# A change to a kernel

A Trainium2 kernel in raw Bass. Each change is traced through the code before it is run; then its result is given, and at the end why.

## The inputs

From the reference program:

~~~python
D_MODEL = 1024
BATCH = 1
SEQ = 256
DEPTH = 2
N_BRANCH = 4
HEAD_DIM = 64
BRANCH_WIDTH = D_MODEL // N_BRANCH
N_HEADS = BRANCH_WIDTH // HEAD_DIM
NORM_EPS = 1e-6
RW_DECAY_LORA = 64
RW_AAA_LORA = 64
RW_GATE_LORA = 128
RW_DECAY_SCALE = 0.606531
RW_LN_EPS = 64e-5
SB_BLOCK = 128
RET_CHUNK = 128
RET_GN_EPS = 1e-5
ROPE_BASE = 10000.0
CONV_WIDTH = 31
CONV_LN_EPS = 1e-5
D_FF = 2816
N_EXPERTS = 8
TOP_K = 2
D_FF_EXPERT = 1408
MOE_BLOCK = 256
RW_IN = 3 * BRANCH_WIDTH + RW_DECAY_LORA + RW_AAA_LORA + RW_GATE_LORA
SB_IN = 3 * BRANCH_WIDTH
RET_IN = 4 * BRANCH_WIDTH
CONV_IN = 2 * BRANCH_WIDTH
N_IN = RW_IN + SB_IN + RET_IN + CONV_IN
MIX_SPLITS = [RW_IN, RW_IN + SB_IN, RW_IN + SB_IN + RET_IN]
RW_SPLITS = [BRANCH_WIDTH, 2 * BRANCH_WIDTH, 3 * BRANCH_WIDTH,
             3 * BRANCH_WIDTH + RW_DECAY_LORA, 3 * BRANCH_WIDTH + RW_DECAY_LORA + RW_AAA_LORA]
RMS_EPS = 1e-6
ROPE_THETA = 500000.0
SSD_HEAD_DIM = 64
SSD_D_INNER = D_MODEL
SSD_GROUPS = 4
def setup_inputs(seed=0):
    out = dict(first_inputs(seed))
    for name, value in second_inputs(seed + 1).items():
        if name != "x":
            out[name + "_2"] = value
    return out
def setup_inputs(seed=0):
    import zlib
    import numpy as np
    out = dict(_drawn_inputs(seed))
    spreads = {}
    factors = {'rw_k_k': 3.319,
     'rw_ln_b': 8.0,
     'sb_q_norm': 2.706,
     'conv_b': 6.321,
     'conv_ln_b': 8.0,
     'even_conv_b_2': 6.727,
     'even_q_norm_2': 8.0,
     'even_k_norm_2': 8.0,
     'odd_norm_w_2': 6.285,
     'odd_q_norm_2': 8.0,
     'odd_k_norm_2': 8.0}
    for name, (base, spread) in spreads.items():
        noise = np.random.default_rng([zlib.crc32(name.encode()), seed]).standard_normal(out[name].shape)
        drawn = base * np.exp(spread * noise) if base else spread * noise
        out[name] = jnp.asarray(drawn.astype(out[name].dtype))
    for name, factor in factors.items():
        out[name] = (out[name] * factor).astype(out[name].dtype)
    return out
~~~

## The kernel

This version passes the check below. Parts that the changes do not touch are left out, as marked.

~~~python
import concourse.bass as bass
from concourse import mybir
from contextlib import ExitStack
from collections import namedtuple
import numpy as np
F = mybir.dt.float32
U32 = mybir.dt.uint32
I32 = mybir.dt.int32
R = mybir.dt.float32r
ALU = mybir.AluOpType
ACT = mybir.ActivationFunctionType
AX = mybir.AxisListType
T = 256
# ... lines 14 to 30 left out
CONSTS = {
# ... lines 32 to 34 left out
    "c2": [("pp", 128), ("cp", 256), ("sp", 256), ("dil", 768), ("ssd", 256), ("cpe", 256), ("spe", 256), ("ca", 256), ("place", 256)],
# ... lines 36 to 42 left out
def consts():
# ... lines 44 to 53 left out
    for key, half, width in (("pr", 32, 64), ("pp", 8, 16)):
# ... lines 55 to 59 left out
        put(key, m)
# ... lines 61 to 64 left out
    put("sr", np.tile(np.sin(ang), (4, 1)))
# ... lines 66 to 69 left out
    s[0:16] = np.tile(np.sin(ang), (2, 1))
    put("cp", np.tile(c, (2, 1)))
    put("sp", np.tile(s, (2, 1)))
    put("cpe", np.tile(c[:, PLACE], (2, 1)))
    put("spe", np.tile(s[:, PLACE], (2, 1)))
# ... lines 75 to 127 left out
MUL, ADD, SUB, MAX, MIN = ALU.mult, ALU.add, ALU.subtract, ALU.max, ALU.min
Load = namedtuple("Load", "src kt n turn place")
def piece_by_piece(w):
    fixed, experts = [], []
    for piece in loads(w)[0]:
        if piece.turn is None:
            fixed.append(piece.src[None])
        elif piece.turn == 0:
# ... lines 136 to 147 left out
def loads(w):
    out, at = [], {}
    def piece(name, j, src):
        at[name, j] = len(out)
        out.append(Load(src, src.shape[0] // 128, src.shape[1], None, sum(z.turn is None for z in out)))
    def expert_piece(name, j, W, r0, r1, c0, c1, turn):
        at[name, j] = len(out)
        out.append(Load(W[:, r0:r1, c0:c1], (r1 - r0) // 128, c1 - c0, turn, sum(z.turn == turn for z in out)))
# ... lines 156 to 171 left out
    def up(name, w1, w3, j, nt):
        for k, W in ((1, w1), (3, w3)):
            piece(f"{name}.{k}", j, W[:, 256 * j:min(256 * j + 256, 128 * nt)])
# ... lines 175 to 217 left out
    def up(self, engine, *name):
        self.count[engine] += 1
        if name:
            assert name not in self.table, name
            self.table[name] = engine, self.count[engine]
        return self.sems[engine], 1
    def on(self, *name):
        engine, value = ("PE", 1) if self.known is None else self.known[name]
        return self.sems[engine], value
# ... lines 227 to 229 left out
    def then_inc(self, sem, n):
        return self
    def wait_ge(self, sem, n):
        return self
# ... lines 234 to 237 left out
def build(nc, w, shapes, cst, par, xT, outT):
    ctx = ExitStack()
    with ctx:
# ... lines 241 to 266 left out
        sems = {"PE": sem("tensor_done"), "V": sem("vector_done"), "A": sem("scalar_done"), "G": sem("gpsimd_done")}
        counts = [Counts(sems)]
        def up(engine, *name):
            return counts[0].up(engine, *name)
        def on(*name):
            return counts[0].on(*name)
# ... lines 273 to 291 left out
        def c(k, p=128, p0=0):
            g, o, n = where[k]
            return CT[g][p0:p0 + p, o:o + n]
        def pc(k, j=0, p0=0, p1=128):
            o, n = poff[k]
            return P_[p0:p1, o + j:o + j + 1]
# ... lines 298 to 312 left out
        def mm(e, out, l, r, start):
            return e.matmul(out, l, r, start=start, stop=True, skip_group_check=True)
# ... lines 315 to 323 left out
        def stt(e, out, a, s, b, o0, o1):
            return e.scalar_tensor_tensor(out=out, in0=a, scalar=s, in1=b, op0=o0, op1=o1)
# ... lines 326 to 338 left out
            e.tensor_tensor(a, a, x, MUL).then_inc(*up("V"))
# ... lines 340 to 344 left out
            e.tensor_tensor(a, a, x, MUL).then_inc(*up("V"))
# ... lines 346 to 349 left out
        def sums(e, cols_, tiles):
            for i in range(2):
                for j, s_ in enumerate(tiles):
                    last = mm(e, cols_[:, i, j, :], s_[:, 128 * i:128 * i + 128], c("blk")[:, 0:65:64], True)
            return last
        def spread(e, b, rs, js):
            for q, j in enumerate(js):
                for i in range(2):
                    for h in range(2):
                        last = mm(e, b[64 * h:64 * h + 64, T * q + 128 * i:T * q + 128 * i + 128],
                                  rs[:, i, j, h:h + 1].broadcast_to([128, 64]), ident, True)
            return last
# ... lines 362 to 433 left out
        def x_done(n, j):
            return ("spread", 7, j) if n == 4 else ("added", n, j)
# ... lines 436 to 443 left out
            e.tensor_tensor(SQ[:, 0:2, :], SQ[:, 0:2, :], SQ[:, 2 * j:2 * j + 2, :], ADD).then_inc(*up("V", "joined", n, j))
# ... lines 445 to 490 left out
        def gain_act(e, n, j):
# ... lines 492 to 495 left out
            for k in (2 * j, 2 * j + 1):
                copy(e, H[0][:, k, :], X[:, k, :], scale=pc(NORM_KEY[n], k)).then_inc(*(up("A", "gained hi", n, j) if k % 2 else up("A")))
        def gain_dve(e, n, j):
            e.wait_ge(*on("gained hi", n, j))
            for k in (2 * j, 2 * j + 1):
                stt(e, H[1][:, k, :], X[:, k, :], pc(NORM_KEY[n], k), H[0][:, k, :].bitcast(F), MUL, SUB).then_inc(
# ... lines 502 to 515 left out
        def norm_dve(e, n, tmp):
            e.wait_ge(*on("wide", n))
            for j in range(8):
                stt(e, tmp[:, j, :], X[:, j, :], pc(NORM_KEY[n], j), WIDE, MUL, MUL).then_inc(*up("V", "normed", n, j))
# ... lines 520 to 524 left out
            e.tensor_tensor(H[1][:, k:k + 2, :], tmp[:, k:k + 2, :], H[0][:, k:k + 2, :].bitcast(F), SUB).then_inc(*up("V", "H lo", n, k))
# ... lines 526 to 601 left out
                column_tile(e, p, bank_of(u), H, 1).then_inc(*up("PE", "used", p))
# ... lines 603 to 718 left out
                e.tensor_tensor(BP[i][1], BV[i], BP[i][0].bitcast(F), SUB).then_inc(*up("V", "branch lo", l, i))
# ... lines 720 to 749 left out
                e.tensor_tensor(Mo, Mo, v, ADD).then_inc(*up("V", "merged", l, n))
# ... lines 751 to 757 left out
        def stick_pe(e, l):
# ... lines 759 to 763 left out
            e.wait_ge(*on("stick factors", l))
            spread(e, bA, r, (0, 1)).then_inc(*up("PE", "stick spread q", l))
            spread(e, bB, r, (2, 3)).then_inc(*up("PE", "stick spread k", l))
# ... lines 767 to 788 left out
        def stick_dve(e, l):
# ... lines 790 to 794 left out
            root(e, x, r, a).then_inc(*up("V", "stick factors", l))
            yield
            e.wait_ge(*on("stick spread q", l))
            for i in range(2):
                stt(e, sq_qk[:, i, :], sq_qk[:, i, :], pc(f"sq{l}"), two(bA)[:, i, :], MUL, MUL).then_inc(*up("V"))
            e.wait_ge(*now("V"))
            ts(e, sq_qk[:, 0:2, :], sq_qk[:, 0:2, :], 0.125, None, MUL).then_inc(*up("V"))
            e.wait_ge(*on("stick spread k", l))
            for i in range(2):
                stt(e, sq_qk[:, 2 + i, :], sq_qk[:, 2 + i, :], pc(f"sk{l}"), two(bB)[:, i, :], MUL, MUL).then_inc(
# ... lines 805 to 843 left out
        def conf_pe(e, l):
# ... lines 845 to 865 left out
            for i in (0, 2):
# ... lines 867 to 871 left out
                last.then_inc(*up("PE", "turned", l, i))
# ... lines 873 to 890 left out
        def head_norm_pe(e, key, y, d, rs, b, b2):
            e.wait_ge(*on("heads", *key))
            for i in range(2):
                last = mm(e, b[:, T * i:T * i + T], c("blk"), y[:, i, :], True)
            last.then_inc(*up("PE", "heads mean", *key))
            yield
            e.wait_ge(*on("heads squares", *key))
            sums(e, table(b2, 2), [d[:, i, :] for i in range(2)]).then_inc(*up("PE", "heads var", *key))
            yield
            e.wait_ge(*on("heads root", *key))
            spread(e, b, factor_view(rs, 2), (0, 1)).then_inc(*up("PE", "heads wide", *key))
            yield
        def head_norm_dve(e, key, y, d, rs, b, b2, eps):
            e.wait_ge(*on("heads mean", *key))
            stt(e, y, two(b), -1.0 / 64, y, MUL, ADD).then_inc(*up("V"))
            e.wait_ge(*now("V"))
            e.tensor_tensor(d, y, y, MUL).then_inc(*up("V", "heads squares", *key))
            yield
            x, r, a = (z[:, 0:8] for z in rs)
            e.wait_ge(*on("heads var", *key))
            ts(e, x, b2[:, 0:8], 1.0 / 64, eps, MUL, ADD).then_inc(*up("V"))
            e.wait_ge(*now("V"))
            root(e, x, r, a).then_inc(*up("V", "heads root", *key))
            yield
            e.wait_ge(*on("heads wide", *key))
            e.tensor_tensor(y, y, two(b), MUL).then_inc(*up("V"))
        def conf_dve(e, l):
# ... lines 918 to 924 left out
            e.tensor_tensor(c_up[:, :, 30:286], acc, d, MUL).then_inc(*up("V"))
            e.wait_ge(*now("V"))
            for i in range(2):
                ts(e, acc[:, i, :], c_up[:, i, 0:T], P_[:, o + 31 * i:o + 31 * i + 1], pc(f"cb{l}", i), MUL, ADD).then_inc(*up("V"))
            for j in range(1, 31):
                for i in range(2):
                    e.wait_ge(sems["V"], now("V")[1] - 1)
# ... lines 932 to 938 left out
            e.tensor_tensor(d, acc, acc, MUL).then_inc(*up("V", "conv squares", l))
# ... lines 940 to 947 left out
            e.tensor_tensor(acc, acc, b[:, 0:T].unsqueeze(1).broadcast_to([128, 2, T]), MUL).then_inc(*up("V"))
            e.wait_ge(*now("V"))
            for i in range(2):
                ts(e, acc[:, i, :], acc[:, i, :], pc(f"cw{l}", i), pc(f"cl{l}", i), MUL, ADD).then_inc(*up("V", "conv affine", l, i))
# ... lines 952 to 956 left out
            for i in (0, 2):
# ... lines 958 to 961 left out
                e.wait_ge(*on("turned", l, i))
                e.tensor_tensor(r_t2, two(bb), bc("sr"), MUL).then_inc(*up("V"))
                e.wait_ge(*now("V"))
                e.tensor_tensor(s_, r_tm, r_t2, ADD).then_inc(*up("V", "rotated", l, i))
# ... lines 966 to 972 left out
                e.tensor_tensor(u[:, 0:256], b2[:, 0:256], dk, MUL).then_inc(*up("V"))
                e.tensor_tensor(u[:, 256:384], b2[:, 256:384], dk[:, 0:128], MUL).then_inc(*up("V", "ret masked", l, h))
# ... lines 975 to 979 left out
            for i in range(2):
                ts(e, y[:, i, :], y[:, i, :], pc(f"gn{l}", i), None, MUL).then_inc(*up("V"))
# ... lines 982 to 1010 left out
        def rwkv_pe(e, l):
# ... lines 1012 to 1036 left out
            spread(e, b6, factor_view(rt3, 2), (0, 1)).then_inc(*up("PE", "kk wide", l))
# ... lines 1038 to 1043 left out
            for n, (s_, b) in enumerate(((v, b6), (sig, b7), (aa, b6))):
# ... lines 1045 to 1051 left out
                last.then_inc(*up("PE", "turned tokens", l, n))
# ... lines 1053 to 1125 left out
        def rwkv_act(e, l):
# ... lines 1127 to 1155 left out
            for n in range(3):
                e.wait_ge(*on("turned tokens", l, n))
# ... lines 1158 to 1182 left out
        def rwkv_dve(e, l):
# ... lines 1184 to 1189 left out
            e.tensor_tensor(rd[:, 6:8, :], pz[:, 6:8, 0:T], pz[:, 6:8, 1:T + 1], SUB).then_inc(*up("V"))
            e.wait_ge(*now("V"))
            for i in (6, 7):
                stt(e, rp[:, i, :], rd[:, i, :], pc(f"mu{l}", i), pz[:, i, 1:T + 1], MUL, ADD).then_inc(
# ... lines 1194 to 1196 left out
            e.tensor_tensor(rd[:, 0:6, :], pz[:, 0:6, 0:T], pz[:, 0:6, 1:T + 1], SUB).then_inc(*up("V"))
# ... lines 1198 to 1200 left out
            for i in range(6):
                stt(e, rp[:, i, :], rd[:, i, :], pc(f"mu{l}", i), pz[:, i, 1:T + 1], MUL, ADD).then_inc(
# ... lines 1203 to 1212 left out
            for i in range(2):
                ts(e, kk[:, i, :], k[:, i, :], pc(f"kk{l}", i), None, MUL).then_inc(*up("V"))
            e.wait_ge(*now("V"))
            e.wait_ge(*on("lora g", l))
            e.tensor_tensor(rtmp, kk, kk, MUL).then_inc(*up("V", "kk squares", l))
            e.wait_ge(*on("Pi", l))
            e.tensor_tensor(cum, cum, sig, SUB).then_inc(*up("V", "decay before", l))
# ... lines 1220 to 1226 left out
            for i in range(2):
                ts(e, rtmp[:, i, :], aa[:, i, :], pc(f"ka{l}", i), om[:, i:i + 1], MUL, ADD).then_inc(*up("V"))
            e.wait_ge(*now("V"))
            e.tensor_tensor(k, k, rtmp, MUL).then_inc(*up("V"))
# ... lines 1231 to 1233 left out
            e.tensor_tensor(kk, kk, two(b6), MUL).then_inc(*up("V"))
            e.wait_ge(*now("V"))
            e.tensor_tensor(be, kk, aa, MUL).then_inc(*up("V"))
            e.wait_ge(*now("V"))
            e.tensor_tensor(be, be, Pi, MUL).then_inc(*up("V", "beta", l))
            e.tensor_tensor(ka, k, Pi, MUL).then_inc(*up("V", "kappa", l))
            for i in range(2):
                stt(e, rtmp[:, i, :], r[:, i, :], pc(f"rk{l}", i), k[:, i, :], MUL, MUL).then_inc(
# ... lines 1242 to 1244 left out
                e.tensor_tensor(AR[:, i, :, 0, :], ch(kk)[:, i], ch(Pm)[:, i], MUL).then_inc(*up("V"))
                e.tensor_tensor(AR[:, i, :, 1, :], ch(r)[:, i], ch(Pp)[:, i], MUL).then_inc(*up("V", "AR", l, i))
            yield
            e.wait_ge(*on("bonus sums", l))
            e.tensor_tensor(bon, two(b7), v, MUL).then_inc(*up("V", "bon", l))
# ... lines 1250 to 1262 left out
                    e.tensor_copy(Ym8[HALVES[q]], eye).then_inc(*up("V"))
                    e.tensor_copy(Xm[HALVES[q]], eye).then_inc(*(up("V", "eye", l) if q else up("V")))
# ... lines 1265 to 1271 left out
                    e.tensor_tensor(Am, m3(Gm)[:, :, 0:64], msk, MUL).then_inc(*up("V", "level mask", l, lv + 1))
                e.wait_ge(*on("X product", l, lv))
                e.tensor_tensor(Xm, Xm, eight(bx), SUB).then_inc(*up("V"))
                e.wait_ge(*on("Y product", l, lv))
                e.tensor_tensor(Ym8, Ym8, eight(by), SUB).then_inc(*up("V", "Y", l, lv))
# ... lines 1277 to 1283 left out
                    e.tensor_tensor(W, W, b6[hs, 0:256], SUB).then_inc(*up("V", "W", l, q))
# ... lines 1285 to 1290 left out
                        e.tensor_tensor(St, St, ps, ADD).then_inc(*up("V"))
# ... lines 1292 to 1299 left out
            for i in range(2):
                ts(e, cum[:, i, :], cum[:, i, :], pc(f"lw{l}", i), pc(f"lb{l}", i), MUL, ADD).then_inc(*up("V"))
            e.wait_ge(*now("V"))
            e.tensor_tensor(cum, cum, bon, ADD).then_inc(*up("V"))
            e.wait_ge(*now("V"))
            e.tensor_tensor(cum, cum, gg, MUL).then_inc(*up("V", "branch", l, 0))
# ... lines 1306 to 1486 left out
        def down_pe(e, name, part, j, nt, first, banks=B[4:8]):
# ... lines 1488 to 1492 left out
            def products(k, d):
                return mm3(e, banks[d // 2][:, T * (d % 2):T * (d % 2) + T], cut(wv, lambda z: z[:, k - 2 * j, 128 * d:128 * d + 128]),
                           part(k), first and k == 0 and d % 2 == 0)
# ... lines 1496 to 1551 left out
            e.tensor_tensor(hid[1][:, 2 * j:2 * j + m, :], v, hid[0][:, 2 * j:2 * j + m, :].bitcast(F), SUB).then_inc(*up("V", "hid lo", name, j))
        def add_X(e, n, j, value, ready):
            e.wait_ge(*ready)
            e.tensor_tensor(X[:, 2 * j:2 * j + 2, :], X[:, 2 * j:2 * j + 2, :], value, ADD).then_inc(*up("V", "added", n, j))
# ... lines 1556 to 1622 left out
        def turn_jobs(p):
            out = {i: [] for i in range(18)}
            if p:
                for s in range(SETS[p - 1]):
                    out[s if p < 8 else 4].append(("turn", p - 1, 2, s))
                for f, i in enumerate((7, 8, 9, 9) if p == 8 else (8, 9, 11, 12)):
                    out[i].append(("scatter", p - 1, f))
            if p < 8:
                for s in range(SETS[p]):
                    out[9 + s if p else 10 + s].append(("turn", p, 0, s))
                    out[14 + s].append(("turn", p, 1, s))
# ... lines 1634 to 1639 left out
        def job_bank(job):
            return B[6] if job[0] == "turn" or job[0] == "scatter" and job[1] == 7 and job[2] % 2 else B[7]
        def job_end(job):
            return {"turn": "hid lo", "scatter": "spread", "gather": "slot lo", "place": "PT"}[job[0]], *job[1:]
# ... lines 1644 to 1671 left out
        def tokens_pe(e, j):
            for i in range(2):
                for k in (2 * j, 2 * j + 1):
                    last = e.transpose(TOKEN_BANK[i][j // 2][:, 128 * (k % 4):128 * (k % 4) + 128], X[:, k, 128 * i:128 * i + 128], ident)
                last.then_inc(*(up("PE", "tokens turned", i, j // 2) if j % 2 else up("PE")))
# ... lines 1677 to 1687 left out
            e.tensor_copy(m_lg, B[5][:, 0:16].rearrange("p (i e) -> p i e", i=2)).then_inc(*up("V"))
# ... lines 1689 to 1695 left out
            e.tensor_copy(m_fx, m_idx).then_inc(*up("V"))
# ... lines 1697 to 1701 left out
            e.tensor_tensor(m_sel, m_s1, m_s2, ADD).then_inc(*up("V", "selected"))
            norm_factor(e, 3)
            e.tensor_tensor(m_gs[:, :, 0:1], m_mx[:, :, 1:2], m_mx[:, :, 0:1], SUB).then_inc(*up("V"))
            e.wait_ge(*now("V"))
            e.tensor_tensor(m_gs[:, :, 0:1], m_gs[:, :, 0:1], rt2[1][:, 0:2].unsqueeze(2), MUL).then_inc(*up("V", "logit gap"))
# ... lines 1707 to 1709 left out
            e.tensor_tensor(m_v, B[5][:, 16:32].rearrange("p (i e) -> p i e", i=2), m_sel, MUL).then_inc(*up("V"))
# ... lines 1711 to 1718 left out
            e.tensor_tensor(m_d, m_d, m_ovf, MUL).then_inc(*up("V"))
            e.wait_ge(*now("V"))
            e.tensor_tensor(m_q, m_q, m_d, ADD).then_inc(*up("V"))
# ... lines 1722 to 1727 left out
            e.tensor_reduce(m_who, m_ids, AX.X, ADD).then_inc(*up("V"))
            e.wait_ge(*now("V"))
            e.tensor_copy(m_int, m_who).then_inc(*up("V", "experts known"))
# ... lines 1731 to 1733 left out
            e.tensor_tensor(m_prod, src.unsqueeze(2).broadcast_to([128, 2, 8, 8]), wide, MUL).then_inc(*up("V"))
            e.wait_ge(*now("V"))
            e.tensor_reduce(dst, m_prod, AX.X, ADD).then_inc(*up("V"))
# ... lines 1737 to 1743 left out
            e.tensor_tensor(m_gs[:, :, 2:3], m_gs[:, :, 0:1], m_gs[:, :, 1:2], MUL).then_inc(*up("V"))
            e.tensor_tensor(m_gt, m_s1, m_gs[:, :, 1:2].broadcast_to([128, 2, 8]), MUL).then_inc(*up("V"))
            e.wait_ge(*now("V"))
            e.tensor_tensor(m_s2, m_s2, m_gs[:, :, 2:3].broadcast_to([128, 2, 8]), MUL).then_inc(*up("V"))
            e.wait_ge(*now("V"))
            e.tensor_tensor(m_gt, m_gt, m_s2, ADD).then_inc(*up("V"))
# ... lines 1750 to 1752 left out
        def places_dve(e, g):
            if g >= 2:
                e.wait_ge(*on("gathered", g - 2, 3))
                p = GROUPS[g - 2][-1]
                e.wait_ge(*on("P turned", p, SETS[p] - 1))
# ... lines 1758 to 1762 left out
        def place_pe(e, p, s, b):
# ... lines 1764 to 1770 left out
            last.then_inc(*up("PE", "P turned", p, s))
        def place_act(e, p, s, b):
            e.wait_ge(*on("P turned", p, s))
# ... lines 1774 to 1786 left out
        def gather_act(e, g, jj, b):
            n_ = PLACES[g]
            e.wait_ge(*on("gathered", g, jj))
            for q in range(2):
                copy(e, m_H[g % 2][0][:, 2 * jj + q, 0:n_], b[:, T * q:T * q + n_], scale=pc("nf1", 2 * jj + q)).then_inc(
                    *(up("A", "slot hi", g, jj) if q else up("A")))
        def gather_dve(e, g, jj, b):
            n_ = PLACES[g]
            e.wait_ge(*on("slot hi", g, jj))
            for q in range(2):
                stt(e, m_H[g % 2][1][:, 2 * jj + q, 0:n_], b[:, T * q:T * q + n_], pc("nf1", 2 * jj + q),
                    m_H[g % 2][0][:, 2 * jj + q, 0:n_].bitcast(F), MUL, SUB).then_inc(*(up("V", "slot lo", g, jj) if q else up("V")))
        def turn_hidden_pe(e, p, ch, s, b):
# ... lines 1800 to 1803 left out
            last.then_inc(*up("PE", "hidden turned", t))
        def turn_hidden_act(e, p, ch, s, b):
            m = CHUNKS[ch][1] // 128
            e.wait_ge(*on("hidden turned", unit[p, ch, s]))
# ... lines 1808 to 1821 left out
        def scatter_dve(e, p, f, b):
            xf = X[:, 2 * f:2 * f + 2, :]
            e.wait_ge(*on("scattered", p, f))
            e.wait_ge(*(on("spread", p - 1, f) if p else on("added", 3, f)))
            e.tensor_tensor(xf, xf, two(b), ADD).then_inc(*up("V", "spread", p, f))
# ... lines 1827 to 1863 left out
        def moe_pe(e):
# ... lines 1865 to 1874 left out
            for p in range(9):
                jobs = turn_jobs(p)
                for i in range(18):
# ... lines 1878 to 1882 left out
                    for job in jobs[i] if (p, i) != (8, 9) else ():
                        e.wait_ge(*on(*JOB_BEFORE[job]))
                        do = {"turn": turn_hidden_pe, "scatter": scatter_pe, "gather": gather_pe, "place": place_pe}[job[0]]
# ... lines 1886 to 1890 left out
        def moe_act(e):
            e.wait_ge(*on("logit gap"))
            exp(e, m_gs[:, :, 0:1], m_gs[:, :, 0:1]).then_inc(*up("A", "gap exp"))
            for h in range(2):
                for i in range(2):
                    e.wait_ge(*on("tokens turned", i, h))
# ... lines 1897 to 1903 left out
            for p in range(9):
                jobs = turn_jobs(p)
                for i in range(18):
                    piece = turn_piece(p, i)
                    if piece is not None:
# ... lines 1909 to 1913 left out
                        if piece[0] == "xu":
                            _, ch, k, h = piece[1]
                            for s in range(SETS[p] if k == h == 1 else 0):
                                t, width = unit[p, ch, s], CHUNKS[ch][1]
                                e.wait_ge(*on(*up_done(p, ch, 1, s)))
                                if t >= 2:
                                    e.wait_ge(*on("hidden turned", t - 2))
# ... lines 1921 to 1927 left out
                    for job in jobs[i]:
                        if job[0] == "turn":
# ... lines 1930 to 1940 left out
        def moe_dve(e):
# ... lines 1942 to 1946 left out
                    e.wait_ge(*on("token hi", i, h))
                    stt(e, m_tok[1][:, i, 512 * h:512 * h + 512], TOKEN_BANK[i][h][:, :], rt2[1][:, i:i + 1],
                        m_tok[0][:, i, 512 * h:512 * h + 512].bitcast(F), MUL, SUB).then_inc(*up("V", "token lo", i, h))
            gates_dve(e)
            for jj in range(4):
                gather_dve(e, 0, jj, PRO_BANKS[jj])
                if jj % 2:
                    rest_piece(e, FIRST + jj // 2, "V")
            for p in range(9):
                jobs = turn_jobs(p)
                if p in PLACED:
                    places_dve(e, PLACED[p])
                for i in range(18):
                    piece = turn_piece(p, i)
                    if piece is not None:
                        if (p, i) != (8, 9):
                            rests(e, li[piece])
                        if piece[0] == "xu":
                            _, ch, k, h = piece[1]
                            for s in range(SETS[p] if h else 0):
                                t, width = unit[p, ch, s], CHUNKS[ch][1]
                                v = m_vb[t % 2][:, 0:width]
                                if k == 1:
                                    e.wait_ge(*on("half tanh", t))
                                    stt(e, v, v, 1.0, B[t % 2][:, 0:width], ADD, MUL).then_inc(*up("V", "gate out", t))
                                else:
                                    e.wait_ge(*on(*up_done(p, ch, 3, s)))
                                    e.wait_ge(*on("gate out", t))
                                    if ch == 0:
                                        e.wait_ge(*on("PT", p, s))
                                    stt(e, v, v, m_gh[:, 2 * p + s:2 * p + s + 1], B[2 + t % 2][:, 0:width], MUL, MUL).then_inc(*up("V", "hidden", t))
                        else:
                            n, half, j = piece[1]
                            for s in range(SETS[n] if j == 2 else 0):
                                y = cut(m_y[s], lambda z: z[:, 512 * half:512 * half + 512])
                                e.wait_ge(*on("slot out hi", n, half, s))
                                e.tensor_tensor(y[1], down_bank(n, half, s)[:, :], y[0].bitcast(F), SUB).then_inc(*up("V", "slot out lo", n, half, s))
                    for job in jobs[i]:
                        if job[0] == "turn":
                            turn_hidden_dve(e, *job[1:], job_bank(job))
                        elif job[0] == "gather":
                            gather_dve(e, *job[1:], job_bank(job))
                        elif job[0] == "scatter":
                            if job[1] == 7 and job[2] in (1, 2):
                                gain_dve(e, 4, job[2] - 1)
                            scatter_dve(e, *job[1:], job_bank(job))
            gain_dve(e, 4, 2)
            gain_dve(e, 4, 3)
            rest_piece(e, li["exbc", 1], "V")
        def moe_pool(e):
            for p in range(8):
                for half in range(2):
                    rest_piece(e, li["xd", (p, half, 2)], "G")
        def qk_evac(e, i, u, b, raw, sq, f0, placed):
            rounds(e, i)
            e.wait_ge(*on("used", i))
            for q in range(2):
                dst, src = raw[:, f0 + q, :], two(b)[:, q, :]
                if placed:
                    dst, src = dst.rearrange("p (a m) -> p m a", a=4), src.rearrange("p (m a) -> p m a", a=4)
                copy(e, dst, src).then_inc(*(up("A", "raw", i) if q else up("A")))
            if u >= 2:
                e.wait_ge(*on("head sums", i - 2))
            e.wait_ge(*on("raw", i))
            e.activation(sq[u % 2], raw[:, f0:f0 + 2, :], ACT.Square).then_inc(*up("A", "out", i))
        def qk_sums(e, i, n, f0, sq):
            e.wait_ge(*on("out", i))
            for q in range(2):
                for h in range(2):
                    last = mm(e, table(B[7], n)[:, h, f0 + q, :], sq[:, q, 128 * h:128 * h + 128], c("blk")[:, 0:65:64], True)
            last.then_inc(*up("PE", "head sums", i))
        def qk_factors(e, i, n, name):
            r, x, a = (z[:, 0:4 * n] for z in (rt_[1], rt_[0], rt_[2]))
            e.wait_ge(*on("head sums", i))
            ts(e, x, B[7][:, 0:4 * n], 1.0 / 64, EPS, MUL, ADD).then_inc(*up("V"))
            e.wait_ge(*now("V"))
            root(e, x, r, a).then_inc(*up("V"))
            e.wait_ge(*now("V"))
            rv_ = factor_view(rt_, n)
            ts(e, rv_[:, :, 0:n // 2, :], rv_[:, :, 0:n // 2, :], -0.125, None, MUL).then_inc(*up("V", "factors", name))
# ... lines 2027 to 2040 stand in the diff
                if s < len(tiles):
                    j, key, is_k = tiles[s]
                    un = tmps[s][2]
                    if s >= 2:
                        e.wait_ge(*on("turn", name, s - 2))
                        e.wait_ge(*on("cos part", name, s - 2))
                    if is_k:
                        e.wait_ge(*on("key factors", name, s))
                        stt(e, un, raw[:, j, :], pc(key), banks2[s % 2][:, 0:T], MUL, MUL).then_inc(*up("V", "unturned", name, s))
                    else:
                        ts(e, un, raw[:, j, :], pc(key), None, MUL).then_inc(*up("V", "unturned", name, s))
# ... lines 2052 to 2058 stand in the diff
                yield
        def turn_pool(e, name, tiles, tmps, pieces={}):
            for s in range(len(tiles) + 1):
                if s:
                    tmp, tm2, un = tmps[s - 1]
                    if s >= 3:
                        e.wait_ge(*on("turned", name, s - 3))
                    e.wait_ge(*on("unturned", name, s - 1))
                    pool_free(e)
                    e.tensor_tensor(tmp, un, c({"even": "cpe", "odd": "cp"}[name]), MUL).then_inc(*up("G", "cos part", name, s - 1))
                if s in pieces:
                    rest_piece(e, pieces[s], "G")
        Case = namedtuple("Case", "after banks parts sums blocks vals out gate part")
        Buffers = namedtuple("Buffers", "v t d m")
        def attend_buffers(ar, n, groups):
            return Buffers([[ar(n) for _ in range(2)] for _ in range(2)], [[ar(n) for _ in range(2)] for _ in range(2)],
                           [[[ar(128) for _ in range(groups)] for _ in range(2)] for _ in range(2)], [ar(3, 2, groups) for _ in range(2)])
        def attend_pe(e, name, cases, z):
            for t in range(len(cases) + 2):
                if t < len(cases):
                    case = cases[t]
                    for a in case.after:
                        e.wait_ge(*on(*a))
                    if t >= 3:
                        e.wait_ge(*on("attended", name, t - 3))
                    if t >= 2:
                        e.wait_ge(*on("weights by key", name, t - 2, 1))
                    for at, n, qs, keys, _, _ in case.parts:
                        for hh in range(2):
                            last = mm(e, case.banks[hh][:, at:at + n], qs(hh), keys(hh), True)
                    last.then_inc(*up("PE", "scores", name, t))
                if 1 <= t <= len(cases):
                    case = cases[t - 1]
                    for hh in range(2):
                        e.wait_ge(*on("diagonal", name, t - 1, hh))
                        for j, k in enumerate(case.blocks):
                            last = mm(e, case.banks[hh][:, 128 * j:128 * j + 128], z.v[(t - 1) % 2][hh][:, 128 * j:128 * j + 128],
                                      z.d[(t - 1) % 2][hh][k], True)
                        last.then_inc(*up("PE", "weights turned", name, t - 1, hh))
                if t >= 2:
                    case = cases[t - 2]
                    if name == "eo" and t == 2:
                        for z_ in v_in:
                            e.wait_ge(z_, 16 * 8 * 3)
                    if name == "oo" and t == 2:
                        e.wait_ge(*on("out", li["ov", 3], 1))
                    for hh in range(2):
                        e.wait_ge(*on("weights by key", name, t - 2, hh))
                    for n, (val, at, w_, to) in enumerate(case.vals):
                        for hh in range(2):
                            last = mm(e, case.banks[0][HALVES[hh], to:to + w_], val(hh), z.t[t % 2][hh][:, at:at + w_], n == 0)
                    last.then_inc(*up("PE", "values", name, t - 2))
                yield
        def attend_dve(e, name, cases, z):
            for t in range(len(cases) + 2):
                if t < len(cases):
                    case, m = cases[t], z.m[t % 2]
                    e.wait_ge(*on("scores", name, t))
                    for hh in range(2):
                        v = z.v[t % 2][hh]
                        if t >= 2:
                            e.wait_ge(*on("weights turned", name, t - 2, hh))
                        for at, n, _, _, f_, mask in case.parts:
                            stt(e, v[:, at:at + n], case.banks[hh][:, at:at + n], f_(hh), mask, MUL, ADD).then_inc(*up("V"))
                        e.wait_ge(*now("V"))
                        for k, (at, n) in enumerate(case.sums):
                            last = e.tensor_reduce(m[:, 0, hh, k:k + 1], v[:, at:at + n], AX.X, MIN)
                            last.then_inc(*(up("V", "top", name, t, hh) if k == len(case.sums) - 1 else up("V")))
                if t >= 2:
                    case = cases[t - 2]
                    o = case.banks[0][:, 0:max(to + w_ for _, _, w_, to in case.vals)]
                    e.wait_ge(*on("values", name, t - 2))
                    if case.gate.shape != o.shape:
                        o = o.rearrange("p (a m) -> p a m", a=2)
                    e.wait_ge(*on("out", li["og", (t - 2) // 2] if name == "oo" else li["eg", (t - 2) // 4]))
                    stt(e, case.out, o, 0.5, case.gate, MUL, MUL).then_inc(*up("V", "attended", name, t - 2))
                if t >= 3 and cases[t - 3].part is not None:
                    attend_rest(e, name, cases[t - 3])
                yield
                if t < len(cases):
# ... lines 2139 to 2146 left out
        def attend_rest(e, name, case):
            j, hi, (whole, lo) = case.part
            e.wait_ge(*on("hid hi", name, j))
            e.tensor_tensor(lo, whole, hi.bitcast(F), SUB).then_inc(*up("V", "hid lo", name, j))
        def attend_act(e, name, cases, z):
            for t in range(len(cases) + 2):
# ... lines 2153 to 2160 left out
                if 1 <= t <= len(cases):
# ... lines 2162 to 2164 left out
                    for hh in range(2):
                        e.wait_ge(*on("weights turned", name, t - 1, hh))
                        copy(e, z.t[(t - 1) % 2][hh][:, 0:n], cases[t - 1].banks[hh][:, 0:n]).then_inc(*up("A", "weights by key", name, t - 1, hh))
                if t < len(cases):
                    yield
                    for hh in range(2):
                        e.wait_ge(*on("one over sum", name, t, hh))
                        if t >= 2:
                            e.wait_ge(*on("weights turned", name, t - 2, hh))
# ... lines 2174 to 2176 left out
                if t >= 2 and cases[t - 2].part is not None:
                    j, hi, (whole, _) = cases[t - 2].part
# ... lines 2179 to 2181 left out
        def out_pe(e, name, part, nt, banks):
            for j in range(nt // 2):
                down_pe(e, name, part, j, nt, j == 0, banks)
# ... lines 2185 to 2227 left out
        def even_case(hp, i):
            own = slice(128 * i, 128 * i + 128)
            def part(g, at, n, ks, mask):
# ... lines 2231 to 2235 left out
            after = [("turned", "even", 6 * hp + 5)]
# ... lines 2237 to 2242 left out
            return Case(after, ((B[0], B[2], B[5])[u % 3], (B[1], B[4])[u % 2]),
                        [part(0, 0, 256, slice(0, 256), dm[:, 256 * i:256 * i + 256]), part(1, 256, 128, own, dm[:, 512:640]),
                         part(2, 384, 128, own, dm[:, 640:768])],
# ... lines 2246 to 2250 left out
        def y_act(e):
            for j in range(4):
                if j == 0:
                    e.wait_ge(*on("turned", "even", 23))
# ... lines 2255 to 2321 left out
        def dil_dve(e):
            for u, (name, j) in enumerate(DIL):
# ... lines 2324 to 2330 left out
                if name == "eqk":
                    rests(e, p)
                    yield
                    if j == 11:
                        qk_factors(e, p, 24, "even")
# ... lines 2336 to 2338 left out
        def ssd_pe(e):
# ... lines 2340 to 2350 left out
            last.then_inc(*up("PE", "dt turned"))
            yield
            e.wait_ge(*on("xbc", 7))
            for n in range(4):
# ... lines 2355 to 2360 left out
                last.then_inc(*up("PE", "x turned", n))
# ... lines 2362 to 2410 left out
        def step_sizes_act(e):
# ... lines 2412 to 2415 left out
            exp(e, nA, pc("eal", 0, 0, 16)).then_inc(*up("A", "A exp"))
# ... lines 2417 to 2443 left out
        def ssd_dve(e):
            yield
            e.wait_ge(*on("dt turned"))
# ... lines 2447 to 2449 left out
            for n in range(4):
                i, f0 = n // 2, 4 * (n % 2)
                e.wait_ge(*on("x turned", n))
# ... lines 2453 to 2457 left out
            for h in range(17):
# ... lines 2459 to 2475 left out
                if h >= 2 and h % 2 == 0:
                    f = h // 2 - 1
                    e.wait_ge(*on("ssd product", h - 1))
                    stt(e, xbc[:, f, :], xbc[:, f, :], pc("eds", f), B[2][:, 0:T], MUL, ADD).then_inc(*up("V", "ssd out", f))
# ... lines 2480 to 2490 left out
            for f in range(8):
                g = f // 2
                stt(e, y[:, f, :], y[:, f, :], pc("esn", f), B[1 + g // 2][:, T * (g % 2):T * (g % 2) + T], MUL, MUL).then_inc(*up("V", "y normed", f))
# ... lines 2494 to 2499 left out
        def even_pe(e):
# ... lines 2501 to 2512 left out
            walk(EVEN, bulk=dil_pe(e), D=ssd_pe(e), Q=turn_pe(e, "even", e_tiles, (B[3], B[7]), e_tmps, 24),
# ... lines 2514 to 2557 left out
        def even_dve(e):
# ... lines 2559 to 2572 left out
            for u in range(13):
# ... lines 2574 to 2595 left out
                else:
                    e.wait_ge(*on("silu", p))
                    stt(e, zs[:, 2 * j:2 * j + 2, :], e_gt, 1.0, two(B[u % 8]), ADD, MUL).then_inc(*up("V", "out", p))
                    if j == 0:
                        ts(e, dtT, dtT, pc("edt", 0, 0, 16), None, ADD).then_inc(*up("V", "dt biased"))
# ... lines 2601 to 2608 left out
            walk(EVEN, reciprocals=True, bulk=dil_dve(e), D=ssd_dve(e), Q=turn_dve(e, "even", e_tiles, (B[3], B[7]), e_tmps, e_raw),
# ... lines 2610 to 2619 left out
        def even_pool(e):
# ... lines 2621 to 2626 left out
            turn_pool(e, "even", e_tiles, e_tmps)
# ... lines 2628 to 2641 left out
        def odd_case(hp):
            ca = c("ca")
            def part(i, at, mask):
# ... lines 2645 to 2649 left out
            after = [("turned", "odd", 2 * hp + 1)]
            if hp == 2:
                after.append(("out", li["ov", 3], 0))
            return Case(after, ((B[0], B[2], B[4])[hp % 3], (B[1], B[3])[hp % 2]),
                        [part(0, 0, ca[:, 128:256]), part(1, 128, ca)], [(0, 128), (128, 256)], [0, 1, 1],
# ... lines 2655 to 2708 left out
        def oddp_dve(e):
            for u, (name, j) in enumerate(ODDP[3:], 3):
# ... lines 2711 to 2717 left out
                if name == "oqk":
                    rests(e, p)
                    if j == 7:
                        qk_factors(e, p, 16, "odd")
# ... lines 2722 to 2729 left out
        def odd_pe(e):
            begin_pe(e, 5, [(li["oqk", 0], B[4]), (li["oqk", 1], B[5]), (li["oqk", 2], B[6])])
            walk(ODD, bulk=oddp_pe(e), Q=turn_pe(e, "odd", o_tiles, (B[6], B[7]), o_tmps, 16),
                 A=attend_pe(e, "oo", o_cases, o_z), O=odd_out_pe(e))
        def odd_act(e):
# ... lines 2735 to 2740 left out
            for j in range(3):
                e.wait_ge(*on("raw", li["oqk", j]))
# ... lines 2743 to 2746 left out
        def odd_dve(e):
# ... lines 2748 to 2752 left out
            for j in range(3):
                widened(e, 5, li["oqk", j], o_raw[:, 2 * j:2 * j + 2, :], B[4 + j]).then_inc(*up("V", "raw", li["oqk", j]))
            walk(ODD, reciprocals=True, bulk=oddp_dve(e), Q=turn_dve(e, "odd", o_tiles, (B[6], B[7]), o_tmps, o_raw),
# ... lines 2756 to 2758 left out
        def odd_pool(e):
            turn_pool(e, "odd", o_tiles, o_tmps, {9: odd_late[0], 11: odd_late[1], 15: odd_late[2]})
# ... lines 2761 to 2797 left out
        def sync_program(e):
# ... lines 2799 to 2804 left out
            for i, piece in enumerate(LOADS):
                if i == 0:
                    continue
                if piece.turn is not None and piece.turn not in who:
                    e.wait_ge(*on("experts known"))
                    who[piece.turn] = e.value_load(m_int[0:1, piece.turn:piece.turn + 1], min_val=0, max_val=7)
# ... lines 2811 to 2825 left out
                raw = raw_of(i)
                if piece.turn is None:
                    src = fixed_w[piece.place]
                else:
                    src = expert_w[bass.ds(who[piece.turn], 1), piece.place].rearrange("x p n -> p (x n)")
                e.dma_start(raw, src[:, 0:piece.kt * piece.n]).then_inc(landed[i % RAW], 16)
# ... lines 2832 to 2863 left out
~~~

## The check

Each version is built for the chip and then run in the instruction-level simulator with its race detector on. The run must end, and the outputs must be finite and agree with the reference within bounds. A version can fail by a data race, a semaphore race, a deadlock, NaN or inf, wrong values, a read of memory that it has not written, or a refusal by the build. The simulator fills memory that was never written with NaN and refuses most reads of bytes that still belong to an earlier tile.

## Change 1, to the kernel above

~~~diff
--- before.py
+++ after.py
@@ -2027,14 +2027,18 @@
         def turn_pe(e, name, tiles, banks2, tmps, n):
             r = factor_view(rt_, n)
             e.wait_ge(*on("factors", name))
+            def key_factors(s):
+                if s < len(tiles) and tiles[s][2]:
+                    spread(e, banks2[s % 2], r, [tiles[s][0]]).then_inc(*up("PE", "key factors", name, s))
             for s in range(len(tiles) + 1):
-                if s < len(tiles) and tiles[s][2]:
-                    if s >= 2:
-                        e.wait_ge(*on("turned", name, s - 2))
-                    spread(e, banks2[s % 2], r, [tiles[s][0]]).then_inc(*up("PE", "key factors", name, s))
-                if s:
+                if s == 0:
+                    key_factors(0)
+                else:
                     e.wait_ge(*on("unturned", name, s - 1))
+                    if s >= 3:
+                        e.wait_ge(*on("sin part", name, s - 3))
                     mm(e, banks2[(s - 1) % 2][:, T:2 * T], c("pp"), tmps[s - 1][2], True).then_inc(*up("PE", "turn", name, s - 1))
+                key_factors(s + 1)
                 yield
         def turn_dve(e, name, tiles, banks2, tmps, raw):
             for s in range(len(tiles) + 1):
@@ -2052,7 +2056,7 @@
                 if s:
                     tmp, tm2, un = tmps[s - 1]
                     e.wait_ge(*on("turn", name, s - 1))
-                    e.tensor_tensor(tm2, banks2[(s - 1) % 2][:, T:2 * T], c({"even": "spe", "odd": "sp"}[name]), MUL).then_inc(*up("V"))
+                    e.tensor_tensor(tm2, banks2[(s - 1) % 2][:, T:2 * T], c({"even": "spe", "odd": "sp"}[name]), MUL).then_inc(*up("V", "sin part", name, s - 1))
                     e.wait_ge(*on("cos part", name, s - 1))
                     e.wait_ge(*now("V"))
                     e.tensor_tensor(raw[:, tiles[s - 1][0], :], tmp, tm2, ADD).then_inc(*up("V", "turned", name, s - 1))
~~~

### Trace

**Step 1. The diff, in order.**
- Hunk 1, `turn_pe`: the spread becomes a local `key_factors(s)`. It is called for tile 0 and then for `s + 1` at the end of each trip. `wait_ge(*on("turned", name, s - 2))` goes. `wait_ge(*on("sin part", name, s - 3))` comes in before the turn matmul. Banks are `banks2`, (B[3], B[7]) for even and (B[6], B[7]) for odd.
- Hunk 2, `turn_dve`: the `tm2` product now registers as `"sin part", name, s - 1`. Its operands are unchanged.

**Step 2. The new name.** `"sin part"` is registered once per tile in `turn_dve` on "V", for s-1 = 0..len-1. PE asks for s-3 from trip 3, so indices 0..len-3. Every index has a producer, and the extra name leaves the V count unchanged.

**Step 3. Shapes and bounds.** `key_factors(s + 1)` on the last trip (s = len) gets len+1, and at s = len-1 it gets len. `s < len(tiles)` stops both. The spread writes `b[64h:64h+64, 0:T]`, columns 0..255 of the bank. The turn writes columns 256..511. At 4 bytes a column, both halves make up one 2 KiB bank.

**Step 4. Start of the stream.** Trip 0 issues factors 0 into bank 0 and factors 1 into bank 1 (where those tiles are keys), one yield earlier than before for tile 1. Is B[7] still being read as the head-sum table? PE first waits on `"factors"`, registered by the last instruction of `qk_factors`, after the `ts` that reads B[7] and a `now("V")` wait. That read is finished. Earlier use of the other bank by streams in `walk` lies in omitted lines.

**Step 5. Deadlock?** At trip s, DVE needs factors s, then turn s-1. PE issues factors s at the end of trip s-1, after turn s-2, which needs only unturned s-2. Turn s-1 needs unturned s-1 and sin part s-3, both earlier in DVE's stream. No cycle appears inside this pair of streams. Pool needs unturned s-1 and turned s-3, also earlier.

**Step 6. Same-byte hazards.** Factors s+1 overwrite columns 0:T of bank (s+1)%2 = (s-1)%2. Where tile s-1 is a key, the last reader is the `stt` for tile s-1, registered `"unturned", s-1`, which PE waits on in the same trip. Turn s-1 overwrites columns T:2T last read by sin part s-3, and the new wait covers that. Byte for byte, both halves are ordered.

**Step 7. Same-bank hazards.** What reads the other half while factors s+1 are being written? Trip 1 on PE: wait for unturned 0, `mm` into bank 0 columns 256:512 (turn 0), then at once `key_factors(2)`, which if tile 2 is a key issues four matmuls into bank 0 columns 0:256. DVE, after unturned 1, waits for turn 0 and runs `e.tensor_tensor(tm2, banks2[0][:, T:2T], ...)`. Its wait is met when the turn matmul completes. The spread follows on PE with no wait on sin part 0. Nothing makes DVE wait for factors 2 before that read either. That wait, if tile 2 is a key, comes in its next trip, after the read.

**Step 8. A middle trip.** s = 10: PE writes turn 9 into bank 1, then factors 11 into bank 1. DVE reads turn 9 from bank 1. PE's most recent sin wait is sin part 7, two tiles short. Only key tiles issue the spread. `e_tiles` and `o_tiles` are not printed, but `is_k` tiles exist by the stream's design, and `even_case` takes six tiles per pair up to index 23. A key with index 2 or more meets this whatever its place.

**Step 9. What the old code ordered.** Factors s waited on `"turned", s - 2`, which follows sin part s-2, the reader of that bank. The removed wait was the bank's guard. The Trainium skill's PSUM page states that TensorE and VectorE may not touch one bank × quadrant together even at disjoint columns, and that the chip raises a collision and does not stall. The spread's two halves cover all four quadrants, and the DVE read covers 128 partitions.

**Step 10. Can another stream close it?** Other `walk` entries on PE may put waits between trips, but turn s-1 and `key_factors(s + 1)` are adjacent with no `yield` between them. No omitted wait can stand there.

**Step 11. Weighing.** Values, bytes, bounds and progress hold. The one fault is the unordered PE write and DVE read in the same bank, met from the first key tile of index 2 or above. The forecast is a PSUM bank conflict, reported as a data race.

Verdict before the run: it fails with a data race (chance of passing: 8 in 100).

### Result

The version failed with a data race.

~~~text
PsumBankConflict: PSUM bank conflict (core 0): DVE READ(b7) and the earlier PE WRITE(b7) both use PSUM bank 7, partitions 0-31, and nothing orders them: the earlier instruction is PE instruction #10721 and engine DVE is only synchronized with PE instructions through #10718.
Prior Instruction I-11961 :  PE Matmult out=[dt.float32@b7_set+128:[[512, 64], [1, 128]]] in=[dt.float32@s_c0_set:[[392, 128], [1, 128]], dt.float32@s_roots_set+168:[[336, 128], [0, 64]]] start_tensor_calc=True stop_tensor_calc=True tile_size=(128, 64) tile_position=(0, 0) 
Current Instruction I-17142 : DVE TensorTensor wait:S[tensor_done]>=709 out=[dt.float32@s_arena_set+22465:[[24072, 128], [1, 256]]] in=[dt.float32@b7_set+256:[[512, 128], [1, 256]], dt.float32@s_c1_set+1920:[[3328, 128], [1, 256]]] op=AluOpType.mult  update:S[vector_done]++1
~~~

## Trying a fix

Step 7 found it. Offset 1920 is `spe`, so DVE reads turn s-1 in `b7+256`, while PE #10721, third `spread` matmul of factors s+1, writes `b7+128`; DVE is synchronized only through #10718. DVE should wait for those factors: unlike a PE wait, this keeps their early issue.

~~~diff
--- before.py
+++ after.py
@@ -2057,4 +2057,6 @@
                     tmp, tm2, un = tmps[s - 1]
                     e.wait_ge(*on("turn", name, s - 1))
+                    if s + 1 < len(tiles) and tiles[s + 1][2]:
+                        e.wait_ge(*on("key factors", name, s + 1))
                     e.tensor_tensor(tm2, banks2[(s - 1) % 2][:, T:2 * T], c({"even": "spe", "odd": "sp"}[name]), MUL).then_inc(*up("V", "sin part", name, s - 1))
                     e.wait_ge(*on("cos part", name, s - 1))
~~~

The sine product now starts after both PE writes to its bank, and the next turn there waits for `"sin part"`. PE issues factors s+1 directly after turn s-1, with no wait between, so no cycle is added. The spread overwrites only columns 0:T; clearing written-bits leaves the turned data readable. The main remaining risk is that the earlier issue of factors 1 meets another stream's use of the second bank in left-out lines. Chance of passing: 86 in 100.

The patched version passed the check.

The run confirms that waiting for factors s+1 before the sine product removes the conflict, and that issuing factors 1 early races with nothing in the simulator; it was not run on a chip. This is a cure: the wait orders the two engines on the bank. It gives up overlap of that product with the spread. A PE wait on `"sin part", name, s - 1` before `key_factors(s + 1)` was another place, untested.

## Why change 1 failed

The deciding rule, from the Trainium skill's PSUM page, is that a bank × quadrant may not be used by two engines at once, even at disjoint columns. Before the change, the wait on `"turned", s - 2` ahead of factors s kept the spread off the bank until the sine product had read it. That page says colliding reads mostly return wrong data, so an overlap would harm a chip (not run).

The trace in hindsight. The forecast was right. Step 7 decided it, and steps 9 and 10 hold: one names the removed guard, the other rules out a hidden wait between the turn and the spread.

Step 5 is false in a detail: "after turn s-2, which needs only unturned s-2". Turn s-2 also waits for `"sin part", name, s - 4` once s is 4 or more. That wait is earlier in DVE's stream, so no deadlock follows.

Step 8 rested on the unprinted `e_tiles` and `o_tiles` for key positions. The result settles it: a key spread met a turn read in bank 7, which takes an odd key index of 3 or more. Step 4's doubt about other streams was not what the message reports, and the patched version, which keeps the early issue, passed.

To carry over. When a wait is moved or replaced so that TensorE can issue a PSUM write earlier, check every VectorE or ScalarE access, read or write, of that bank × quadrant that nothing orders against the write, including accesses of disjoint columns, rather than only readers of the bytes being overwritten.
